# A change to a kernel

A Trainium2 kernel in Tile. Each change is traced through the code before it is run; then its result is given, and at the end why.

## The inputs

From the reference program:

~~~python
D_MODEL = 1024
BATCH = 1
SEQ = 1024
DEPTH = 1
DEC_BATCH = 8
DEC_SEQ = 4
PAST_LEN = 8192
PAGE_SIZE = 128
D_MIX = D_MODEL
D_SSD = D_MIX // 2
SSD_HEAD_DIM = 64
SSD_HEADS = D_SSD // SSD_HEAD_DIM
SSD_GROUPS = 2
SSD_STATE = 128
SSD_CONV_W = 4
SSD_CHUNK = 128
SSD_CONV_DIM = D_SSD + 2 * SSD_GROUPS * SSD_STATE
D_S5 = D_MIX - D_SSD
S5_CH = 16
S5_GROUPS = D_S5 // S5_CH
S5_STATE = 64
S5_DT_MIN = 0.001
S5_DT_MAX = 0.1
SSD_DT_MIN = 0.001
SSD_DT_MAX = 0.1
D_FF = -(-8 * D_MODEL // (3 * 256)) * 256
IN_PROJ = D_SSD + SSD_CONV_DIM + SSD_HEADS + D_S5
N_ADA = 6
EPS = 1e-6
kernel_name = "hymba_ssd_s5_adaln_decode_step"
~~~

The reference program's inputs, by name, type and shape:

~~~text
x_prompt: float32 [1, 1024, 1024]
x_sample: float32 [8, 4, 1024]
c_prompt: float32 [1, 1024]
c_sample: float32 [8, 1024]
state_ssd: float32 [1, 8, 8, 64, 128]
state_conv: float32 [1, 8, 3, 1024]
state_s5_re: float32 [1, 8, 32, 64]
state_s5_im: float32 [1, 8, 32, 64]
w_ada: float32 [1, 1024, 6144]
b_ada: float32 [1, 6144]
norm1_g: float32 [1, 1024]
w_in: float32 [1, 1024, 2056]
conv_w: float32 [1, 4, 1024]
conv_b: float32 [1, 1024]
ssd_dt_bias: float32 [1, 8]
ssd_A_log: float32 [1, 8]
ssd_D: float32 [1, 8]
ssd_norm_g: float32 [1, 512]
s5_A_re: float32 [1, 32, 64]
s5_A_im: float32 [1, 32, 64]
s5_log_step: float32 [1, 32]
s5_B_re: float32 [1, 32, 64, 16]
s5_B_im: float32 [1, 32, 64, 16]
s5_C_re: float32 [1, 32, 16, 64]
s5_C_im: float32 [1, 32, 16, 64]
s5_D: float32 [1, 512]
w_glu: float32 [1, 512, 512]
b_glu: float32 [1, 512]
w_out: float32 [1, 1024, 1024]
norm2_g: float32 [1, 1024]
w_ffn_gate: float32 [1, 1024, 2816]
w_ffn_up: float32 [1, 1024, 2816]
w_ffn_down: float32 [1, 2816, 1024]
w_ada_f: float32 [1024, 2048]
b_ada_f: float32 [2048]
normf_g: float32 [1024]
~~~

## The kernel

This version passes the check below. Parts that the changes do not touch are left out, as marked.

~~~python
import numpy as np
import concourse.bass as bass
from concourse import mybir
F32 = mybir.dt.float32
F32R = mybir.dt.float32r
I32 = mybir.dt.int32
AF = mybir.ActivationFunctionType
ALU = mybir.AluOpType
# ... lines 9 to 16 stand in the diff
               ("mgt", 128), ("dmask", 16), ("same", 8), ("scmask", 64)):
    CST[_n] = (_o, _w)
    _o += _w
    if _n == "msgt":
        CST1 = _o
# ... lines 22 to 34 left out
MAN = {mybir.EngineType.PE}
MAN0 = {mybir.EngineType.PE, mybir.EngineType.DVE, mybir.EngineType.Activation, mybir.EngineType.Pool}
def build(tc, nc, A, O):
    V, S, G, T, SY = nc.vector, nc.scalar, nc.gpsimd, nc.tensor, nc.sync
    mult, add, sub = ALU.mult, ALU.add, ALU.subtract
    uid = [0]
    def nm(p):
        uid[0] += 1
        return f"{p}_{uid[0]}"
    stack = []
    def pool(name, side="left", **k):
        p = tc.tile_pool(name=name, bufs=k.pop("bufs", 1), side=side, **k)
        h = p.__enter__()
        stack.append((name, p))
        return h
    def close(name):
        for i in range(len(stack) - 1, -1, -1):
            if stack[i][0] == name:
                stack.pop(i)[1].__exit__(None, None, None)
                return
    cp = pool("const")
    st = pool("stream")
    ub = pool("ub")
# ... lines 58 to 65 left out
    drp = pool("dram", space=DRAM)
# ... lines 67 to 69 left out
    def dma(o, i):
        if anchor[0] is None:
            return SY.dma_start(o, i)
        with tc.issue_after(anchor[0].ins):
            return SY.dma_start(o, i)
    def tl(p, shape, tag, dt=F32, bufs=1):
        return p.tile(shape, dt, tag=tag, name=nm(tag), bufs=bufs)
    def ps(shape=(128, 512)):
        return phase["pool"].tile(list(shape), F32, tag="ps", name=nm("ps"), bufs=phase["ps"])
    def psm():
        return phase["pool"].tile([128, 512], F32, tag="mm", name=nm("mm"), bufs=phase["mm"])
    def tt(e, o, a, b, op):
        e.tensor_tensor(o, a, b, op)
    def ts(o, a, s1, s2=None, o0=mult, o1=add, e=None):
        if s2 is None:
            (e or V).tensor_scalar(o, a, s1, None, o0)
        else:
            (e or V).tensor_scalar(o, a, s1, s2, o0, o1)
    def stt(o, a, s, b, o0, o1):
        V.scalar_tensor_tensor(o, a, s, b, o0, o1)
    def act(o, a, f, bias=0.0, scale=1.0):
        S.activation(o, a, f, bias=bias, scale=scale)
    def mm(o, l, r, start=True, stop=True):
        T.matmul(o, l, r, start=start, stop=stop)
# ... lines 94 to 97 left out
    C = {n: cst[:, o:o + w] if o < CST1 else cst2[:, o - CST1:o - CST1 + w] for n, (o, w) in CST.items()}
    P = {n: par[:, o:o + w] if o < PAR1 else par2[:, o - PAR1:o - PAR1 + w] for n, (o, w) in PAR.items()}
    ones = tl(cp, [128, 128], "ones")
    V.memset(ones, 1.0)
    ident = C["ident"]
    c1 = tl(cp, [128, 64], "c1")
    cs = tl(cp, [128, 8, 32], "cs")
    mod = tl(cp, [128, 64, 9], "mod")
    def raw_tile():
        return tl(st, [128, 2048], "raw", bufs=2)
    def split_h(raw, h, e, to=None):
        hi, lo = to or [tl(st, [128, 1024], t, F32R, bufs=2) for t in ("wh", "wl")]
        r = raw[:, 1024 * h:1024 * h + 1024]
        act(hi, r, AF.Copy)
        tt(e, lo, r, hi.bitcast(F32), sub)
        return hi, lo
    def split_w(raw, lo_eng):
        return [split_h(raw, h, lo_eng[h] if type(lo_eng) is tuple else lo_eng) for h in range(2)]
    def pair(src, lo_eng=G):
        raw = raw_tile()
        dma(raw, src)
        return split_w(raw, lo_eng)
    def group(o, wk, rk, mid=None):
        n = len(wk)
        for s in range(3):
            for k in range(n):
                if mid and n * s + k in mid:
                    mid[n * s + k]()
                w = wk[k][1 if s == 2 else 0]
                r = rk[k][1 if s == 1 else 0]
                mm(o, w, r, start=(s == 0 and k == 0), stop=(s == 2 and k == n - 1))
    def ada_load(m0, n, p, tag, bufs):
        raw = tl(p, [128, 1024 * n], tag, bufs=bufs).rearrange("p (k c) -> p k c", k=8)
        ld = dma(raw, A["w_ada"][m0 // 2].rearrange("p (k c) -> p k c", c=256)[:, :, 128 * (m0 % 2):128 * (m0 % 2 + n)])
        return raw, ld
    def ada_mm(raw, n, pt="pa"):
        pa = pap.tile([128, 512], F32, tag=pt, name=nm("pa"), bufs=1)
# ... lines 135 to 152 left out
    def ada(m0, n, p, tag, bufs, pt="pa"):
        raw, ld = ada_load(m0, n, p, tag, bufs)
        ada_fin(m0, n, *ada_mm(raw, n, pt))
        return ld
    ada_next = [16]
    def ada_more(n):
        for _ in range(n):
            if ada_next[0] < 64:
                ada(ada_next[0], 1, st, "arw", 1)
                ada_next[0] += 1
    ada_raw = [None]
    ada_open = [None]
    def ada_a():
        m = ada_next[0]
        if ada_raw[0] is not None:
            ada_open[0] = (m, 1) + ada_mm(ada_raw[0], 1)
            m = ada_next[0] = m + 1
        ada_raw[0] = ada_load(m, 1, st, "arw", 1)[0] if m < 64 else None
    def ada_b():
        ada_fin(*ada_open[0])
# ... lines 173 to 182 stand in the diff
        if table:
            act(t, ms, AF.Sqrt)
            V.reciprocal(y, t)
        else:
            V.tensor_scalar(it, ms.bitcast(I32), 1, None, ALU.logical_shift_right)
            yield
            V.tensor_scalar(it, it, -1, 0x5F3759DF, mult, add)
            yield
        for r in (2,) if table else range(3):
# ... lines 192 to 197 left out
    def root_table(src):
        dm = tl(cp, [128, 1], "dm")
        act(dm, src, AF.Square)
        act(dm, dm, AF.Sqrt)
    def nbt(pt="nb"):
        return pap.tile([128, 512], F32, tag=pt, name=nm("nb"), bufs=1)
    def rstd(accs, w, pt, table=False):
        p1, rs, n, steps = rstd_steps(accs, w, pt, table)
        for _ in steps:
            pass
        return p1, rs, n
    def rstd_steps(accs, w, pt, table=False):
        p1 = nbt(pt)
# ... lines 211 to 215 left out
        rs = tl(cp, [128, 4], "rs", bufs=2)[:, 0:n]
        return p1, rs, n, rsqrt_steps(rs, p1[:, 384:384 + 2 * n].rearrange("p (c z) -> p c z", z=2)[:, :, 0], n,
                                      1.0 / 1024, table)
    def spread(p1, rs, n):
        for c in range(n):
            mm(p1[:, 128 * c:128 * c + 128], rs[:, c:c + 1].to_broadcast([128, 128]), ident)
        return p1
    def norm_mod(b, k, d, x, rstd, ia, ib, w):
        wp = w if b < 2 else 256
        stt(d[:, 0:wp], x[:, 0:wp], mod[:, ia + k, 0:1], rstd[:, 0:wp], mult, mult)
        if b == 2:
            a = mod[:, ia + k, 1:9].unsqueeze(2).to_broadcast([128, 8, 4])
            bb = mod[:, ib + k, 1:9].unsqueeze(2).to_broadcast([128, 8, 4])
            dv = d[:, 256:288].rearrange("p (b l) -> p b l", l=4)
# ... lines 230 to 232 left out
    def bias_hl(b, k, d, ib, hi, lo, w, full, e):
        wp = w if b < 2 else 256
# ... lines 235 to 242 left out
    def sq_acc(acc, src, w, first, e, p=None, bufs=2):
# ... lines 244 to 251 left out
    def ub_tiles(b):
        w = BL[b][1]
        return (tl(ub, [128, 8, w], f"uh{b}", F32R), tl(ub, [128, 8, w], f"ul{b}", F32R))
# ... lines 255 to 260 left out
        raw = tl(xp, [128, 2048], "araw", bufs=3).rearrange("p (k c) -> p k c", k=8)
# ... lines 262 to 268 left out
        c0, w = BL[b]
# ... lines 270 to 303 left out
        c0, w = BL[b]
# ... lines 305 to 308 left out
        wp = BL[b][1] if b < 2 else 256
# ... lines 310 to 322 left out
    og = {}
    def u_mm(b, k):
        w = BL[b][1]
        for hh, p in ((0, 0), (0, 2), (1, 0), (1, 2), (0, 1), (1, 1)):
# ... lines 327 to 335 left out
        c0, w = BL[b]
# ... lines 337 to 347 left out
        rs = tl(cp, [128, 9], "rs", bufs=2)[:, 0:3 * n]
# ... lines 349 to 356 left out
        rb = tl(xp, [128, w], f"rb{b}")
        act(rb, PQ[b][:, 0:w], AF.Copy)
        RB.append(rb)
        og[1, b] = ps()
    def warm(n):
        for _ in range(n):
            mm(og[0, 2][:, 0:128], ones, ones)
    def wk8(w):
        return [(w[0][:, 128 * k:128 * k + 128], w[1][:, 128 * k:128 * k + 128]) for k in range(8)]
# ... lines 366 to 371 left out
    U = [ub_tiles(b) for b in range(3)]
    dtraw = tl(cp, [128, 9, 8], "dtraw")
    with tc.manual_schedule(engines=MAN0):
# ... lines 375 to 387 left out
        rs = stat_r(0, 2)
# ... lines 389 to 422 left out
        rs = stat_r(2, 1)
# ... lines 424 to 463 left out
    og = [og[hh, b] for hh in range(2) for b in range(3)]
    ws = pair(A["w_in"][1], V)
# ... lines 466 to 485 left out
    tmp = tl(st, [128, 1024], "arw")
# ... lines 487 to 514 left out
    p1 = nbt("pa")
# ... lines 516 to 529 left out
    ta, tb, tn = s16("ta"), s16("tb"), s16("tn")
# ... lines 531 to 547 left out
    step, mag, th = s16("step"), s16("mag"), s16("th")
# ... lines 549 to 585 left out
    def cmul(e, ore, oim, ar, ai, br, bi, t1, t2, conj=False):
# ... lines 587 to 655 left out
        t0 = 4 * q
# ... lines 657 to 689 left out
        for g2 in range(2):
# ... lines 691 to 696 left out
        ks = tl(s5, [128, 240], "ks")
# ... lines 698 to 719 left out
        t0 = 4 * q
# ... lines 721 to 735 left out
        t1, t2 = tl(s5, sq3, "tp1"), tl(s5, sq3, "tp2")
        g2 = tl(s5, [128, 2, 4, 128], "g2", bufs=2)
# ... lines 738 to 815 left out
        for b, (c0, wd) in enumerate(BL):
# ... lines 817 to 831 left out
    ws = pair(A["w_in"][2], G)
# ... lines 833 to 842 left out
    for i in range(4):
        ws = pair(A["w_in"][4 + i], G)
        for h in range(2):
            xst = conv_tile((4, 5, 6, 7, 0, 1, 2, 3)[2 * i + h], ws[h])
            ada_more(2)
    dma(O["convp"], convp)
    dma(O["convs"], convs)
    close("s5")
# ... lines 851 to 859 stand in the diff
    def z_unit(h, b):
        c0, wd = BL[b]
        o = in_group(ws[h], b)
        act(yT[:, 2 + h, c0:c0 + wd], o[:, 0:wd], AF.Copy)
    ST = {}
    def ct(c, shape, tag, bufs):
        if c == 8:
            return tl(sd, shape, tag + "8")
        return tl(sd, shape, tag, bufs=bufs)
# ... lines 869 to 888 left out
    def ssd_a(c):
# ... lines 890 to 911 left out
        rows = [slice(0, n)] if c < 8 else [slice(32 * j, 32 * j + 32) for j in range(4)]
# ... lines 913 to 1014 left out
    def smp_state(q, js):
# ... lines 1016 to 1018 left out
        for g in range(2):
            for j in js:
                r = slice(32 * j, 32 * j + 32)
                mm(pst[j][:, 256 * g:256 * g + 256], Bm[r, g],
                   s["Xd"][r, 4 * g:4 * g + 4].rearrange("p h q -> p (h q)"))
        for j in js:
# ... lines 1025 to 1051 stand in the diff
    ts(bg2, P["b_glu"], 0.5)
# ... lines 1053 to 1073 stand in the diff
            for i in range(2):
                sq_acc(acc, yT[:, 2 * g + i, c0:c0 + w], w, i == 0, V)
            GN[b].append(acc)
    def gn_stat(b):
        p1 = nbt()
        for g in range(2):
            for c in range(3):
                i = 6 * g + 2 * c
                mm(p1[:, 384 + i:385 + i], GN[b][g][:, 128 * c:128 * c + 128], ones[:, 0:1])
        rs = tl(gl, [128, 6], "grs", bufs=2)
# ... lines 1084 to 1102 stand in the diff
    PG, PV = [G] * 4, [G, V, G, V]
    with tc.manual_schedule(engines=MAN):
        ada_a()
        glu_load(0)
        z_unit(0, 0)
# ... lines 1108 to 1114 left out
        dma(yT[:, 0:2, :], zd.rearrange("m p t -> p m t"))
        smp_load(0)
        ssd_a(1)
        h = ssd_b(0, None)
        ssd_a(8)
        smp_out(0)
# ... lines 1121 to 1126 stand in the diff
        glu_in(0)
        ssd_yd(8)
        h = ssd_b(1, h)
        ssd_a(2)
        ssd_r(3, PV)
        glu_in(1)
        ada_a()
        ada_b()
# ... lines 1135 to 1168 left out
        gn_out(0, 0)
        h = ssd_b(5, h)
        gn_sq(1)
        glus(wg, 2)
        gn_out(0, 1)
        glus(wg, 2)
        ada_a()
        ssd_a(7)
# ... lines 1177 to 1192 stand in the diff
    ada_more(40 - ada_next[0])
    close("sd")
# ... lines 1195 to 1494 stand in the diff
            s5p=(128, 2, 16), s5s=(128, 2, 16, 8))
def pack(I):
    f = np.float32
    I = {k: np.asarray(v) for k, v in I.items()}
    A = {}
    x = np.concatenate([I["x_prompt"][0], I["x_sample"].reshape(32, 1024)], 0)
    A["xT"] = x.T.reshape(8, 128, 1056)
    wa = np.concatenate([I["w_ada"][0], I["w_ada_f"]], 1)
    A["w_ada"] = wa.reshape(8, 128, 32, 256).transpose(2, 1, 0, 3).reshape(32, 128, 2048)
    def tiles(w, kt):
        n = w.shape[1] // 128
        t = w.reshape(kt, 128, n, 128).transpose(2, 1, 0, 3).reshape(n, 128, kt * 128)
        return t
    def pairs(t):
        n = t.shape[0] // 2
        return t.reshape(n, 2, 128, t.shape[2]).transpose(0, 2, 1, 3).reshape(n, 128, -1)
    wi = I["w_in"][0]
    wt = np.concatenate([wi[:, 1544:2056], wi[:, 0:512], wi[:, 1024:1536], wi[:, 512:1024]], 1)
    A["w_in"] = pairs(tiles(wt, 8))
    wd = np.zeros((1024, 32), f)
# ... lines 1515 to 1529 stand in the diff
        a = a.reshape(16, 2, 64, *r)
        return np.moveaxis(a, 0, 2).reshape(128, 16, *r)
    A["s5bc"] = np.stack([gp(I["s5_B_re"][0]), gp(I["s5_B_im"][0]),
                          gp(I["s5_C_re"][0].transpose(0, 2, 1)), gp(I["s5_C_im"][0].transpose(0, 2, 1))], 1)
    A["s5v"] = np.concatenate([gp(I["s5_A_re"][0]), gp(I["s5_A_im"][0]),
                               gp(np.broadcast_to(I["s5_log_step"][0][:, None], (32, 64)))], 1)
    def col(v):
        return v.reshape(-1, 128).T
# ... lines 1538 to 1577 left out
def unpack(R):
    y = R["yT"].reshape(1024, 1056).T
    yp = np.ascontiguousarray(y[:1024]).reshape(1, 1024, 1024)
# ... lines 1581 to 1592 left out
    return tuple(np.ascontiguousarray(a) for a in o)
def kernel(**inputs):
# ... lines 1595 to 1599 left out
    A = {n: nc.dram_tensor(n, a.shape, F32, kind="ExternalInput").ap() for n, a in arrays.items()}
    O = {n: nc.dram_tensor(n, s, F32, kind="ExternalOutput").ap() for n, s in OUTS.items()}
# ... lines 1602 to 1605 left out
~~~

## The check

Each version is built for the chip and then run in the instruction-level simulator with its race detector on. The run must end, and the outputs must be finite and agree with the reference within bounds. A version can fail by a data race, a semaphore race, a deadlock, NaN or inf, wrong values, a read of memory that it has not written, or a refusal by the build. The simulator fills memory that was never written with NaN and refuses most reads of bytes that still belong to an earlier tile. Tile gives a tile its slot at its first write; tiles of one tag take their slots in the order in which the code first writes them, while other ready work may be reordered; a deadlock over slots is found when the kernel is built.

## Change 1, to the kernel above

~~~diff
--- before.py
+++ after.py
@@ -9,8 +9,8 @@
 PSUM = bass.MemoryType.PSUM
 DRAM = bass.MemoryType.DRAM
 BL = ((0, 384), (384, 384), (768, 288))
-NF = 22
-GROUPS = (4, 4, 4, 3, 3, 4)
+NB = 264
+NP = 11
 CST = {}
 _o = 0
 for _n, _w in (("ident", 128), ("mle", 128), ("sel", 9), ("smq", 2), ("msle", 32), ("msgt", 32),
@@ -173,10 +173,10 @@
     def rsqrt(o, ssq, n, scale, table=False):
         for _ in rsqrt_steps(o, ssq, n, scale, table):
             pass
-    def rsqrt_steps(o, ssq, n, scale, table=False):
-        ms = tl(cp, [128, 9], "rq_m", bufs=2)[:, 0:n]
-        t = tl(cp, [128, 9], "rq_t", bufs=2)[:, 0:n]
-        it = tl(cp, [128, 9], "rq_i", I32, bufs=2)[:, 0:n]
+    def rsqrt_steps(o, ssq, n, scale, table=False, rows=128):
+        ms = tl(cp, [128, 9], "rq_m", bufs=2)[0:rows, 0:n]
+        t = tl(cp, [128, 9], "rq_t", bufs=2)[0:rows, 0:n]
+        it = tl(cp, [128, 9], "rq_i", I32, bufs=2)[0:rows, 0:n]
         ts(ms, ssq, scale, 1e-6, mult, add)
         yield
         y = it.bitcast(F32)
@@ -851,9 +851,9 @@
     close("s5c")
     close("cv")
     psum_phase("2", 2, 4)
-    yp = pool("yp")
+    yp = pool("yp", side="right")
     yT = tl(yp, [128, 4, 1056], "yT")
-    gl = pool("gl")
+    gl = pool("gl", side="right")
     sd = pool("sd", side="right")
     xadv = xad.rearrange("m p t -> p m t")
     ws = pair(A["w_in"][3], G)
@@ -1025,27 +1025,29 @@
             hb = HS.pop(4 * q + j)
             tt(V, hb, hb, pst[j], add)
             dma(O["ssds"][4 * q + j], hb)
-    MX = [ub_tiles(b) for b in range(3)]
-    def natural(gq, b):
-        n = 48 if b < 2 else 32
-        return gq[:, :, 8 + 48 * b:8 + 48 * b + n].rearrange("p i n -> p n i")
+    MXT = {}
+    def mix_tiles():
+        close("ub")
+        mxp = pool("mx")
+        for h in range(2):
+            for k in range(8):
+                for n in range(2):
+                    MXT[h, k, n] = tl(mxp, [128, 528], f"m{h}{k}{n}", F32R)
+        return mxp
+    def mx(h, k, b):
+        return MXT[h, k, b // 2][:, NB * (b % 2):NB * (b % 2) + NB]
     def glu_load(q):
         GQ[q] = tl(gl, [128, 8, 136], "gq")
         dma(GQ[q], ygd[128 * q:128 * q + 128])
     GQ = {}
     def glu_in(q):
         gq = GQ.pop(q)
-        for b in range(3):
-            wp = 384 if b < 2 else 256
-            mh, ml_ = MX[b]
-            parts = [(natural(gq, b), slice(0, wp), 8)]
-            if b == 2:
-                parts.append((gq[:, 0:4, 0:8].rearrange("p l n -> p n l"), slice(256, 288), 4))
-            for src, sl, r in parts:
-                hi = mh[:, q, sl].rearrange("p (n r) -> p n r", r=r)
-                lo = ml_[:, q, sl].rearrange("p (n r) -> p n r", r=r)
-                act(hi, src, AF.Copy)
-                tt(G, lo, src, hi.bitcast(F32), sub)
+        for n, c0, c1, part in ((0, 0, 528, gq[:, :, 8:74]), (1, 0, 496, gq[:, :, 74:136]),
+                                (1, 496, 528, gq[:, 0:4, 0:8])):
+            src = part.rearrange("p i n -> p n i")
+            hi, lo = (MXT[h, q, n][:, c0:c1].rearrange("p (n r) -> p n r", r=src.shape[2]) for h in range(2))
+            act(hi, src, AF.Copy)
+            tt(G, lo, src, hi.bitcast(F32), sub)
         if q < 3:
             glu_load(q + 1)
     bg2 = tl(cp, [128, 4], "bg2")
@@ -1053,21 +1055,20 @@
     def glu_unit(wg, m, b):
         wv = [(wg[m // 2][0][:, 512 * (m % 2) + 128 * k:512 * (m % 2) + 128 * k + 128],
                wg[m // 2][1][:, 512 * (m % 2) + 128 * k:512 * (m % 2) + 128 * k + 128]) for k in range(4)]
-        c0, w = BL[b]
-        mh, ml_ = MX[b]
+        w = NB
         o = psm()
-        group(o[:, 0:w], wv, [(mh[:, k, :], ml_[:, k, :]) for k in range(4)])
+        group(o[:, 0:w], wv, [(mx(0, k, b), mx(1, k, b)) for k in range(4)])
         sg = tl(gl, [128, 384], "sg", bufs=2)[:, 0:w]
         act(sg, o[:, 0:w], AF.Tanh, bias=bg2[:, m:m + 1], scale=0.5)
         act(sg, sg, AF.Copy, 0.5, 0.5)
         gf = tl(gl, [128, 384], "gf", bufs=2)[:, 0:w]
-        tt(V, gf, mh[:, m, :].bitcast(F32), ml_[:, m, :].bitcast(F32), add)
+        tt(V, gf, mx(0, m, b).bitcast(F32), mx(1, m, b).bitcast(F32), add)
         tt(V, gf, gf, sg, mult)
-        act(mh[:, 4 + m, :], gf, AF.Copy)
-        tt(G, ml_[:, 4 + m, :], gf, mh[:, 4 + m, :].bitcast(F32), sub)
+        act(mx(0, 4 + m, b), gf, AF.Copy)
+        tt(G, mx(1, 4 + m, b), gf, mx(0, 4 + m, b).bitcast(F32), sub)
     GN = {}
     def gn_sq(b):
-        c0, w = BL[b]
+        c0, w = NB * b, NB
         GN[b] = []
         for g in range(2):
             acc = tl(gl, [128, 384], "gac", bufs=2)
@@ -1084,19 +1085,19 @@
         rsqrt(rs, p1[:, 384:396].rearrange("p (c z) -> p c z", z=2)[:, :, 0], 6, 1.0 / 256)
         GN[b] = rs
     def gn_out(b, g):
-        c0, w = BL[b]
-        mh, ml_ = MX[b]
+        c0, w = NB * b, NB
         rs = GN[b]
         pb = nbt()
         for c in range(3):
-            mm(pb[:, 128 * c:128 * c + 128], rs[:, 3 * g + c:3 * g + c + 1].to_broadcast([128, 128]), ident)
+            n = min(128, w - 128 * c)
+            mm(pb[:, 128 * c:128 * c + n], rs[:, 3 * g + c:3 * g + c + 1].to_broadcast([128, 128]), ident[:, 0:n])
         for i in range(2):
             m = 2 * g + i
             gf = tl(gl, [128, 384], "gf", bufs=2)[:, 0:w]
             stt(gf, yT[:, m, c0:c0 + w], P["norm_g"][:, m:m + 1], pb[:, 0:w], mult, mult)
-            act(mh[:, m, :], gf, AF.Copy)
-            tt(G, ml_[:, m, :], gf, mh[:, m, :].bitcast(F32), sub)
-    GU = [(m, b) for b in range(3) for m in range(4)]
+            act(mx(0, m, b), gf, AF.Copy)
+            tt(G, mx(1, m, b), gf, mx(0, m, b).bitcast(F32), sub)
+    GU = [(m, b) for b in range(4) for m in range(4)]
     def glus(wg, n):
         for _ in range(n):
             glu_unit(wg, *GU.pop(0))
@@ -1121,6 +1122,7 @@
         z_unit(1, 1)
         ssd_r(2, PV)
         z_unit(1, 2)
+        mxp = mix_tiles()
         wg = pair(A["w_glu"])
         act(yT[:, 2:4, :], yT[:, 2:4, :], AF.Silu)
         y_gate(0, HS.pop("Ec"))
@@ -1177,16 +1179,22 @@
         gn_stat(1)
         ada_b()
         h = ssd_b(6, h)
+        gn_sq(2)
         ada_a()
         glus(wg, 4)
         ada_b()
         h = ssd_b(7, h)
+        gn_sq(3)
+        gn_stat(2)
         gn_out(1, 1)
         gn_out(1, 0)
-    gn_sq(2)
-    gn_stat(2)
-    gn_out(2, 0)
-    gn_out(2, 1)
+        glus(wg, 2)
+        gn_stat(3)
+        gn_out(2, 0)
+        gn_out(2, 1)
+        glus(wg, 2)
+        gn_out(3, 0)
+        gn_out(3, 1)
     dma(O["ssdp"], h)
     ada_next[0] += 1
     ada_fin(ada_next[0] - 1, 1, *ada_mm(ada_raw[0], 1))
@@ -1195,300 +1203,393 @@
     close("gl")
     close("yp")
     psum_phase("3", 6, 0)
-    x2p = pool("x2", side="right")
-    x2 = tl(x2p, [128, 8, 1056], "x2")
-    acc2 = [tl(x2p, [128, 384], "acc2", bufs=4) for b in range(3)]
-    def residual(o, m, b, ig, c0=None, w=None):
-        if c0 is None:
-            c0, w = BL[b]
-        wp = w if b < 2 else 256
-        d = x2[:, m, c0:c0 + wp]
-        stt(d, o[:, 0:wp], mod[:, ig + m, 0:1], d, mult, add)
-        if b == 2:
-            tmp = tl(x2p, [128, 8, 4], "rtmp", bufs=2)
-            tt(V, tmp, o[:, 256:288].rearrange("p (b l) -> p b l", l=4),
-               mod[:, ig + m, 1:9].unsqueeze(2).to_broadcast([128, 8, 4]), mult)
-            ds_ = x2[:, m, 1024:1056].rearrange("p (b l) -> p b l", l=4)
+    vb0 = pool("vb0")
+    x2p1 = pool("x2p1")
+    x2p0 = pool("x2p0")
+    hpA = pool("hpA", side="right")
+    x2 = [tl(p, [128, 8, 528], "x2") for p in (x2p0, x2p1)]
+    acc2 = [tl(x2p1, [128, NB], f"acc{b}") for b in range(4)]
+    x2d = drp.tile([128, 8, 1056], F32, tag="x2d", name="x2d")
+    hd = {(p, n): drp.tile([128, NB * NP], F32, tag=f"hd{p}{n}", name=f"hd{p}{n}") for p in range(1, 8) for n in range(2)}
+    wd = [drp.tile([4, 128, 128 * NP], F32, tag=f"wd{q}", name=f"wd{q}") for q in range(4)]
+    def residual(o, m, b):
+        n, c0 = b // 2, NB * (b % 2)
+        wp = NB if b < 3 else 232
+        d = x2[n][:, m, c0:c0 + wp]
+        stt(d, o[:, 0:wp], mod[:, 16 + m, 0:1], d, mult, add)
+        if b == 3:
+            tmp = tl(x2p1, [128, 8, 4], "rtmp", bufs=2)
+            tt(V, tmp, o[:, 232:264].rearrange("p (b l) -> p b l", l=4),
+               mod[:, 16 + m, 1:9].unsqueeze(2).to_broadcast([128, 8, 4]), mult)
+            ds_ = x2[1][:, m, 496:528].rearrange("p (b l) -> p b l", l=4)
             tt(V, ds_, ds_, tmp, add)
-    def out_group(w, m, b):
-        c0, wd = BL[b]
+    def square(acc, src, first):
+        if first:
+            act(acc, src, AF.Square)
+        else:
+            sq = tl(cp, [128, 384], "sq", bufs=2)[:, 0:NB]
+            act(sq, src, AF.Square)
+            tt(V, acc, acc, sq, add)
+    def out_group(w, m, b, mid=None):
         o = psm()
-        group(o[:, 0:wd], wk8(w), [(MX[b][0][:, k, :], MX[b][1][:, k, :]) for k in range(8)])
-        residual(o, m, b, 16)
-        sq_acc(acc2[b], x2[:, m, c0:c0 + wd], wd, m == 0, V)
-    hp = pool("hp")
-    VV = []
-    def norm2_a(b, k):
-        c0, w = BL[b]
-        if k % 2 == 0:
-            N2[b, k // 2] = tl(hp, [128, 1056], ("hh", "hl")[k // 2 % 2], F32, bufs=5)
-        t = N2[b, k // 2][:, 384 * (k % 2):384 * (k % 2) + w]
-        norm_mod(b, k, t, x2[:, k, c0:c0 + w], Q[b], 32, 24, w)
-    def norm2(b, k):
-        c0, w = BL[b]
-        if k == 0:
-            VV.append(ub_tiles(b))
-        for j in range(k + 2 if k else 0, min(k + 2, 7) + 1):
-            norm2_a(b, j)
-        t = N2[b, k // 2][:, 384 * (k % 2):384 * (k % 2) + w]
-        bias_hl(b, k, t, 24, VV[b][0][:, k, :], VV[b][1][:, k, :], w, b == 2 or k % 4 != 3, G)
-    def gate_mm(w, b, mid=None):
-        o = psm()
-        group(o[:, 0:BL[b][1]], wk8(w), [(VV[b][0][:, k, :], VV[b][1][:, k, :]) for k in range(8)], mid)
-        return o
-    def gated(og, ou, hh_, hl_, b):
-        c0, w = BL[b]
-        sg = tl(hp, [128, 384], "sgt", bufs=2)[:, 0:w]
-        act(sg, og[:, 0:w], AF.Silu)
-        tt(V, sg, sg, ou[:, 0:w], mult)
-        act(hh_[:, c0:c0 + w], sg, AF.Copy)
-        tt(V, hl_[:, c0:c0 + w], sg, hh_[:, c0:c0 + w].bitcast(F32), sub)
-    N2 = {}
-    Q = [None] * 3
+        group(o[:, 0:NB], wk8(w), [(mx(0, k, b), mx(1, k, b)) for k in range(8)], mid)
+        residual(o, m, b)
+        n = b // 2
+        square(acc2[b], x2[n][:, m, NB * (b % 2):NB * (b % 2) + NB], m == 0)
+        if b % 2:
+            dma(x2d[:, m, 528 * n:528 * n + 528], x2[n][:, m, :])
+    def stat(accs, p1, i, table):
+        for e, acc in enumerate(accs):
+            for c in range(3):
+                q = i + 6 * e + 2 * c
+                mm(p1[0:88, q:q + 1], acc[:, 88 * c:88 * c + 88], ones[:, 0:1])
+        n = 3 * len(accs)
+        rs = tl(cp, [128, 9], "rs", bufs=2)[0:88, 0:n]
+        return rs, rsqrt_steps(rs, p1[0:88, i:i + 2 * n].rearrange("p (c z) -> p c z", z=2)[:, :, 0], n, 1.0 / 1024, table, 88)
+    def flat(rs, e, pb):
+        for c in range(3):
+            mm(pb[:, 88 * c:88 * c + 88], rs[:, 3 * e + c:3 * e + c + 1].to_broadcast([88, 128]), ident[0:88, 0:88])
+    PL = [[(mxp, f"m{h}{k}{n}") for k in range(8) for h in range(2)] for n in range(2)]
+    PL[0] = [(vb0, f"v{i}") for i in range(12)] + PL[0]
+    PLACE = {}
+    VF = [{}, {}]
+    def place(at, dt=F32R):
+        return at[0].tile([128, 2, NB], dt, tag=at[1], name=nm(at[1]), bufs=1)
+    def norm2(n, rb):
+        x = x2[n]
+        wp = 528 if n == 0 else 496
+        for kh in range(2):
+            for e in range(2):
+                d = x[:, 4 * kh:4 * kh + 4, NB * e:NB * e + NB]
+                tt(V, d, d, rb[e][:, 0:NB].unsqueeze(1).to_broadcast([128, 4, NB]), mult)
+            for k in range(4 * kh, 4 * kh + 4):
+                d = x[:, k, 0:wp]
+                if k % 2:
+                    act(d, d, AF.Identity, bias=mod[:, 24 + k, 0:1], scale=mod[:, 32 + k, 0:1])
+                else:
+                    ts(d, d, mod[:, 32 + k, 0:1], mod[:, 24 + k, 0:1])
+            if n:
+                dv = x[:, 4 * kh:4 * kh + 4, 496:528].rearrange("p k (b l) -> p k b l", l=4)
+                for q, op in ((32, mult), (24, add)):
+                    tt(V, dv, dv, mod[:, q + 4 * kh:q + 4 * kh + 4, 1:9].unsqueeze(3).to_broadcast([128, 4, 8, 4]), op)
+        b11, b12, b21, b22 = (x[:, 4 * kh:4 * kh + 4, NB * e:NB * e + NB] for kh in range(2) for e in range(2))
+        def form(p, src, e):
+            PLACE[n, p] = PL[n][0:4]
+            del PL[n][0:4]
+            VF[n][p] = []
+            for h in range(2):
+                s = src[:, 2 * h:2 * h + 2]
+                hi, lo = (place(PLACE[n, p][2 * h + i]) for i in range(2))
+                act(hi, s, AF.Copy)
+                tt(e, lo, s, hi.bitcast(F32), sub)
+                VF[n][p] += [(hi[:, i], lo[:, i]) for i in range(2)]
+        form(1, b11, V)
+        tt(V, b11, b12, b11, sub)
+        tt(V, b12, b22, b12, sub)
+        form(3, b22, G)
+        tt(V, b22, b22, b11, sub)
+        form(6, b22, V)
+        form(5, b11, G)
+        form(2, b21, V)
+        form(7, b12, G)
+        tt(V, b21, b21, b22, sub)
+        form(4, b21, V)
+    ORD = (1, 6, 5, 2, 7, 4, 3)
+    OPEN = (1, 6, 5, 4)
+    BANK = {1: 1, 2: 1, 6: 6, 7: 6, 5: 5, 3: 5, 4: 4}
+    WS = [(st, "wh", 2), (st, "wl", 2), (st, "wh", 2), (st, "wl", 2), (hpA, "wf", 1)]
+    wsi = [0]
+    def wslot():
+        p, t, n = WS[wsi[0] % len(WS)]
+        wsi[0] += 1
+        return tl(p, [128, 1024], t, F32R, bufs=n)
+    def product(o, wv, xv, first, mid=None):
+        n = len(wv)
+        for s in range(3):
+            for k in range(n):
+                if mid and n * s + k in mid:
+                    mid[n * s + k]()
+                T.matmul(o, wv[k][1 if s == 2 else 0], xv[k][1 if s == 1 else 0], start=first and s == 0 and k == 0,
+                         stop=(s == 2 and k == n - 1), skip_group_check=True)
+    def gu_forms(j, mat):
+        raw = raw_tile()
+        dma(raw, A["w_gu"][j, mat])
+        a11, a12, a21, a22 = (raw[:, 512 * q:512 * q + 512] for q in range(4))
+        sm = tl(st, [128, 1024], "arw")
+        a, c = sm[:, 0:512], sm[:, 512:1024]
+        F = {}
+        def form(p, src):
+            t = wslot()
+            hi, lo = t[:, 0:512], t[:, 512:1024]
+            act(hi, src, AF.Copy)
+            tt(G, lo, src, hi.bitcast(F32), sub)
+            F[p] = [(hi[:, 128 * k:128 * k + 128], lo[:, 128 * k:128 * k + 128]) for k in range(4)]
+        form(1, a11)
+        tt(V, a, a21, a22, add)
+        tt(V, c, a, a11, sub)
+        form(6, c)
+        form(5, a)
+        form(2, a12)
+        tt(V, a, a11, a21, sub)
+        form(7, a)
+        form(4, a22)
+        tt(V, c, a12, c, sub)
+        form(3, c)
+        return F
+    HB = [{}, {}]
+    def gt(p, t, n):
+        return tl(p, [128, NB], f"{t}{n}")
+    def hid(j, p, n, t):
+        dma(hd[p, n][:, NB * j:NB * j + NB], t)
+    def post(j, mat, p, n):
+        s = HB[n]
+        o = s[BANK[p]][:, 0:NB]
+        q = "gu"[mat]
+        if p == 1:
+            s["X"] = gt(hpA, q + "x", n)
+            act(s["X"], o, AF.Copy)
+        elif p == 6:
+            s["U"] = gt(hpA, q + "u", n)
+            tt(V, s["U"], s["X"], o, add)
+        elif p == 2:
+            if mat == 0:
+                s["h11"] = gt(hpA, "g1", n)
+                act(s["h11"], o, AF.Silu)
+            else:
+                tt(V, s["h11"], s["h11"], o, mult)
+                hid(j, 1, n, s["h11"])
+        elif p == 7:
+            tt(V, s["X"], s["X"], o, add)
+            e = gt(hpA, "g2" if mat == 0 else "ue", n)
+            tt(V, e, s["X"], s[5][:, 0:NB], add)
+            if mat == 0:
+                s["h22"] = e
+                act(e, e, AF.Silu)
+            else:
+                tt(V, s["h22"], s["h22"], e, mult)
+                hid(j, 3, n, s["h22"])
+        elif p == 4:
+            x = s["X"]
+            tt(V, x, x, o, add)
+            if mat == 0:
+                s["h21"] = x
+                act(x, x, AF.Silu)
+            else:
+                tt(V, s["h21"], s["h21"], x, mult)
+                hid(j, 2, n, s["h21"])
+        elif p == 3:
+            u = s["U"]
+            tt(V, u, u, o, add)
+            if mat == 0:
+                s["h12"] = u
+                act(u, u, AF.Silu)
+                return
+            h11, h12, h21, h22 = (s[t] for t in ("h11", "h12", "h21", "h22"))
+            tt(V, h12, h12, u, mult)
+            t1, t2, t4 = (gt(hpB, t, n) for t in ("ta", "tb", "tc"))
+            tt(G, t1, h12, h11, sub)
+            hid(j, 5, n, t1)
+            tt(G, h12, h22, h12, sub)
+            hid(j, 7, n, h12)
+            tt(G, t2, h22, t1, sub)
+            hid(j, 6, n, t2)
+            tt(G, t4, h21, t2, sub)
+            hid(j, 4, n, t4)
+    def gu(j, mat, ns, F, mids={}):
+        for p in ORD:
+            for n in ns:
+                if p in OPEN:
+                    HB[n][p] = psm()
+                product(HB[n][BANK[p]][:, 0:NB], F[p], VF[n][p], p in OPEN, mids.get((p, n)))
+                post(j, mat, p, n)
+    def dn_sums(j):
+        raw = raw_tile()
+        dma(raw.rearrange("p (q c) -> p q c", q=16), A["w_dn"].rearrange("q p c -> p q c")[:, :, 128 * j:128 * j + 128])
+        a11, a12, a21, a22 = (raw[:, 512 * q:512 * q + 512] for q in range(4))
+        sm = tl(st, [128, 1024], "arw")
+        a, c = sm[:, 0:512], sm[:, 512:1024]
+        tt(V, a, a21, a22, add)
+        tt(V, c, a, a11, sub)
+        tt(V, a21, a11, a21, sub)
+        tt(V, a12, a12, c, sub)
+        for q, t in enumerate((a, c, a21, a12)):
+            dma(wd[q].rearrange("m p c -> p m c")[:, :, 128 * j:128 * j + 128], t.rearrange("p (m c) -> p m c", m=4))
     anchor[0] = xst
-    for i in range(4):
-        ws = pair(A["w_out"][i])
-        for hh in range(2):
-            dma(x2[:, 2 * i + hh, :], A["xT"][2 * i + hh])
-        if i < 3:
-            for b in range(3):
-                for hh in range(2):
-                    out_group(ws[hh], 2 * i + hh, b)
-    raw = raw_tile()
-    dma(raw, A["w_gu"][0])
-    with tc.manual_schedule(engines=MAN0):
-        hh_ = tl(hp, [128, 1056], "hh", F32R, bufs=5)
-        hl_ = tl(hp, [128, 1056], "hl", F32R, bufs=5)
-        def stat(b):
-            Q[b] = rstd_steps([acc2[b]], BL[b][1], ("nb", "pa")[b % 2], True)
-        def step(b, n):
-            for _ in range(n):
-                next(Q[b][3], None) if type(Q[b]) is tuple else 0
-        def flat(b):
-            Q[b] = spread(*Q[b][:3])
-        def last(hh, b, mid=None):
-            o = psm()
-            group(o[:, 0:BL[b][1]], wk8(ws[hh]), [(MX[b][0][:, k, :], MX[b][1][:, k, :]) for k in range(8)], mid)
-            return o
-        def sqr(hh, b):
-            c0, wd = BL[b]
-            SQ[b] = tl(cp, [128, 384], "sq", bufs=2)
-            act(SQ[b][:, 0:wd], x2[:, 6 + hh, c0:c0 + wd], AF.Square)
-        def addsq(b):
-            wd = BL[b][1]
-            tt(V, acc2[b][:, 0:wd], acc2[b][:, 0:wd], SQ[b][:, 0:wd], add)
-        def res(o, hh, b):
-            residual(o, 6 + hh, b, 16)
-        SQ = {}
-        root_table(x2[:, 0, 0:1])
-        o = last(0, 0)
-        res(o, 0, 0)
-        sqr(0, 0)
-        addsq(0)
-        o = last(1, 0)
-        res(o, 1, 0)
-        sqr(1, 0)
-        addsq(0)
-        oa = last(0, 1, {13: lambda: (stat(0), step(0, 99)), 20: lambda: flat(0)})
-        ob = last(1, 1, {})
-        wgt = split_h(raw, 0, G, [tl(hp, [128, 1056], t, F32R, bufs=5)[:, 0:1024] for t in ("hh", "hl")])
-        norm2(0, 0)
-        res(oa, 0, 1)
-        sqr(0, 1)
-        norm2(0, 1)
-        addsq(1)
-        norm2(0, 2)
-        norm2(0, 3)
-        res(ob, 1, 1)
-        sqr(1, 1)
-        norm2(0, 4)
-        addsq(1)
-        oc = last(0, 2, {20: lambda: stat(1)})
-        norm2(0, 5)
-        step(1, 2)
-        wup = split_h(raw, 1, G)
-        0
-        norm2(0, 6)
-        step(1, 99)
-        od = last(1, 2, {8: lambda: flat(1)})
-        0
-        res(oc, 0, 2)
-        sqr(0, 2)
-        norm2(0, 7)
-        0
-        addsq(2)
-        og = gate_mm(wgt, 0)
-        norm2(1, 0)
-        norm2(1, 1)
-        res(od, 1, 2)
-        sqr(1, 2)
-        norm2(1, 2)
-        addsq(2)
-        ou = gate_mm(wup, 0, {8: lambda: stat(2)})
-        norm2(1, 3)
-        norm2(1, 4)
-        norm2(1, 5)
-        step(2, 2)
-        norm2(1, 6)
-        step(2, 99)
-        norm2(1, 7)
-        gated(og, ou, hh_, hl_, 0)
-        og = gate_mm(wgt, 1, {8: lambda: flat(2)})
-        ou = gate_mm(wup, 1)
-        for k in range(0, 8):
-            norm2(2, k)
-        gated(og, ou, hh_, hl_, 1)
-        og = gate_mm(wgt, 2)
-        ou = gate_mm(wup, 2)
-        gated(og, ou, hh_, hl_, 2)
-    yTv = O["yT"].rearrange("k p t -> p k t")
-    def final_mul(k, pb, rb, c0, w, on_g):
-        d = x2[:, k, c0:c0 + w]
-        if on_g:
-            tt(G, d, d, rb, mult)
-        else:
-            tt(V, d, d, pb[:, 0:w], mult)
-    def final_add(b, k, c0, w, on_v, nd):
-        wp = w if b < 2 else 256
-        d = x2[:, k, c0:c0 + w]
-        if on_v:
-            ts(d[:, 0:wp], d[:, 0:wp], mod[:, 56 + k, 0:1], mod[:, 48 + k, 0:1])
-        else:
-            act(d[:, 0:wp], d[:, 0:wp], AF.Identity, bias=mod[:, 48 + k, 0:1], scale=mod[:, 56 + k, 0:1])
-        if b == 2:
-            dv = d[:, 256:288].rearrange("p (b l) -> p b l", l=4)
-            for q, op in ((56, mult), (48, add)):
-                tt(V, dv, dv, mod[:, q + k, 1:9].unsqueeze(2).to_broadcast([128, 8, 4]), op)
-        if k % nd == nd - 1:
-            ks = slice(k + 1 - nd, k + 1)
-            dma(yTv[:, ks, c0:c0 + w], x2[:, ks, c0:c0 + w])
-    f0 = 0
-    for gi, gn in enumerate(GROUPS):
-        last = gi == len(GROUPS) - 1
-        hts = []
-        for f in range(f0, f0 + gn):
-            if f:
-                wgt, wup = pair(A["w_gu"][f])
-                hh_ = tl(hp, [128, 1056], "hh", F32R, bufs=5)
-                hl_ = tl(hp, [128, 1056], "hl", F32R, bufs=5)
-                for b in range(3):
-                    og = gate_mm(wgt, b)
-                    ou = gate_mm(wup, b)
-                    gated(og, ou, hh_, hl_, b)
-            hts.append((hh_, hl_))
-            ada_more(2 if f < 4 else 1)
-        f0 += gn
-        if last:
-            root_table(hts[-1][0][:, 1055:1056].bitcast(F32))
-            ws = []
-            spare = [t.rearrange("p k t -> p (k t)") for t in ub_tiles(0)]
-            for i in range(2):
-                raw = raw_tile()
-                dma(raw, A[f"w_dn{gi}"][:, 2048 * i:2048 * i + 2048])
-                for hh in range(2):
-                    q = 2 * i + hh
-                    if q < 2:
-                        hi, lo = (tl(st, [128, 1024], t, F32R, bufs=2) for t in ("wh", "wl"))
-                    else:
-                        hi, lo = (t[:, 1024 * (q - 2):1024 * (q - 2) + 1024] for t in spare)
-                    r = raw[:, 1024 * hh:1024 * hh + 1024]
-                    act(hi, r, AF.Copy)
-                    tt(G, lo, r, hi.bitcast(F32), sub)
-                    ws.append((hi, lo))
-            pieces = ((0, 0, 512), (2, 768, 288), (1, 512, 256))
-            on_g = ((0, 2, 4, 6, 7,), (0, 2, 4, 6, 7,), (1, 4, 6,))
-            on_v = ((), (2, 6,), (3, 5, 7,))
-            pend, nrm = None, {}
-            sqt = tl(ub, [128, 8, 384], "uh1").rearrange("p k t -> p (k t)").rearrange("p (m t) -> p m t", t=512)
-            acct = tl(ub, [128, 8, 384], "ul1").rearrange("p k t -> p (k t)").rearrange("p (m t) -> p m t", t=512)
-            rbt = tl(ub, [128, 8, 288], "uh2").rearrange("p k t -> p (k t)")
-            def norm_a():
-                i, accs, w = pend
-                nrm[i] = rstd(accs, w, ("nb", "pa")[i % 2], True)
-            def norm_b():
-                i, accs, w = pend
-                pb = spread(*nrm[i])
-                rb = rbt[:, 512 * i:512 * i + w]
-                act(rb, pb[:, 0:w], AF.Copy)
-                nrm[i] = pb, rb
-            def norm_m(k):
-                i, accs, w = pend
-                final_mul(k, *nrm[i], pieces[i][1], w, k in on_g[i])
-            def norm_o(k):
-                i, accs, w = pend
-                final_add(*pieces[i][:1], k, *pieces[i][1:], k in on_v[i], (1, 1, 2)[i])
-            with tc.manual_schedule(engines=MAN0):
-                for i, (b, c0, w) in enumerate(pieces):
-                    accs = [acct[:, 2 * i + e] for e in range(2)]
-                    adds = []
-                    hk = ((0, 2), (2, 4), (3, 5))[i]
-                    for m in range(8):
-                        wv = []
-                        for k in range(gn):
-                            q, o_ = divmod(128 * (gn * m + k), 1024)
-                            wv.append((ws[q][0][:, o_:o_ + 128], ws[q][1][:, o_:o_ + 128]))
-                        o = psm()
-                        group(o[:, 0:w], wv, [(x[0][:, c0:c0 + w], x[1][:, c0:c0 + w]) for x in hts])
-                        if pend and m == hk[0]:
-                            norm_a()
-                        if pend and m == hk[1]:
-                            norm_b()
-                        residual(o, m, b, 40, c0, w)
-                        xm = x2[:, m, c0:c0 + w]
-                        if m < 2:
-                            if w % 128:
-                                V.memset(accs[m][:, w:384], 0.0)
-                            act(accs[m][:, 0:w], xm, AF.Square)
-                        elif i == 2 and m >= 6:
-                            accs.append(sqt[:, m - 2])
-                            act(accs[-1][:, 0:w], xm, AF.Square)
-                        else:
-                            act(sqt[:, m - 2, 0:w], xm, AF.Square)
-                            adds.append((V if m % 2 else G, accs[m % 2][:, 0:w], sqt[:, m - 2, 0:w]))
-                        while len(adds) > (2 if m < 7 else 0):
-                            e, a, q = adds.pop(0)
-                            tt(e, a, a, q, add)
-                        if pend:
-                            for k in range(8):
-                                if ((9, 9, 9, 9, 9, 9, 9, 9), (4, 4, 4, 5, 5, 6, 6, 7), (5, 5, 6, 6, 7, 7, 9, 9))[i][k] == m:
-                                    norm_m(k)
-                            for k in range(8):
-                                if ((9, 9, 9, 9, 9, 9, 9, 9), (5, 5, 6, 6, 6, 7, 7, 7), (6, 6, 7, 7, 9, 9, 9, 9))[i][k] == m:
-                                    norm_o(k)
-                    if i == 2:
-                        for k in range(8):
-                            if ((9, 9, 9, 9, 9, 9, 9, 9), (4, 4, 4, 5, 5, 6, 6, 7), (5, 5, 6, 6, 7, 7, 9, 9))[i][k] > 7:
-                                norm_m(k)
-                        for k in (4, 5, 6, 7)[:0]:
-                            norm_o(k)
-                        old, pend = pend, (i, accs, w)
-                        norm_a()
-                        pend = old
-                        for k in (4, 5, 6, 7)[0:]:
-                            norm_o(k)
-                    pend = (i, accs, w)
-                norm_b()
-                for k in range(8):
-                    norm_m(k)
-                for k in (0, 1, 2, 3, 4, 5, 6, 7):
-                    norm_o(k)
-            break
+    Q = {}
+    with tc.manual_schedule(engines=MAN):
         for i in range(4):
+            ws = pair(A["w_out"][i])
+            for hh in range(2):
+                for n in range(2):
+                    dma(x2[n][:, 2 * i + hh, :], A["xT"][2 * i + hh][:, 528 * n:528 * n + 528])
+            if i < 3:
+                for b in range(4):
+                    for hh in range(2):
+                        out_group(ws[hh], 2 * i + hh, b)
+        root_table(x2[0][:, 0, 0:1])
+        def q_stat(n, table):
+            rb = [nbt("nb"), nbt("pa")]
+            rs, steps = stat(acc2[2 * n:2 * n + 2], rb[0], 384, table)
+            for _ in steps:
+                pass
+            Q[n] = rs, rb
+        def q_flat(n):
+            rs, rb = Q[n]
+            for e in range(2):
+                flat(rs, e, rb[e])
+            norm2(n, rb)
+        for b in range(2):
+            for hh in range(2):
+                out_group(ws[hh], 6 + hh, b)
+        out_group(ws[0], 6, 2, {22: lambda: q_stat(0, True)})
+        out_group(ws[1], 7, 2)
+        out_group(ws[0], 6, 3, {4: lambda: q_flat(0)})
+        out_group(ws[1], 7, 3)
+        close("x2p0")
+        vb1 = pool("vb1", side="right")
+        PL[1] += [(vb1, f"w{i}") for i in range(12)]
+        F = gu_forms(0, 0)
+        gu(0, 0, (0,), F, {(5, 0): {0: lambda: q_stat(1, False)}, (7, 0): {0: lambda: q_flat(1)}})
+        close("x2p1")
+        hpB = pool("hpB")
+        gu(0, 1, (0,), gu_forms(0, 1))
+        WS += [(hpB, "wg", 2)] * 2
+        for mat in range(2):
+            gu(0, mat, (1,), gu_forms(0, mat))
+        for j in range(1, NP):
+            for mat in range(2):
+                gu(j, mat, (0, 1), gu_forms(j, mat))
+            dn_sums(j - 1)
+            if j == NP - 1:
+                dn_sums(j)
+        DS = [at for p in (1, 6, 5, 4, 3) for n in range(2) for at in PLACE[n, p]]
+        dsi = [0]
+        RT = {}
+        for ab, q in (((1, 2), 2), ((1, 1), 2), ((2, 1), 7), ((2, 2), 7)):
+            for n in range(2):
+                at = PLACE[(0 if ab in ((1, 2), (2, 1)) else 1), q]
+                RT[ab + (n,)] = [place(at[2 * n + i], F32) for i in range(2)]
+        def tok(p, n):
+            out = []
+            for jj in range(6):
+                w = min(2, NP - 2 * jj)
+                hi, lo = (place(DS[(dsi[0] + i) % len(DS)]) for i in range(2))
+                dsi[0] += 2
+                t = tl(hpB, [128, 2, NB], "ts", bufs=4)[:, 0:w]
+                dma(t, hd[p, n][:, 528 * jj:528 * jj + NB * w].rearrange("p (w c) -> p w c", w=w))
+                act(hi[:, 0:w], t, AF.Copy)
+                tt(V, lo[:, 0:w], t, hi[:, 0:w].bitcast(F32), sub)
+                out += [(hi[:, i], lo[:, i]) for i in range(w)]
+            return out
+        def dn_form(p, mp, spare=False):
             raw = raw_tile()
-            dma(raw[:, 0:256 * gn], A[f"w_dn{gi}"][i])
-            hi = tl(st, [128, 1024], "wh", F32R, bufs=2)
-            lo = tl(st, [128, 1024], "wl", F32R, bufs=2)
-            act(hi[:, 0:256 * gn], raw[:, 0:256 * gn], AF.Copy)
-            tt(G, lo[:, 0:256 * gn], raw[:, 0:256 * gn], hi[:, 0:256 * gn].bitcast(F32), sub)
-            for hh in range(2):
-                m = 2 * i + hh
-                off = 128 * gn * hh
-                wv = [(hi[:, off + 128 * k:off + 128 * k + 128], lo[:, off + 128 * k:off + 128 * k + 128])
-                      for k in range(gn)]
-                for b, (c0, w) in enumerate(BL):
-                    o = psm()
-                    group(o[:, 0:w], wv, [(x[0][:, c0:c0 + w], x[1][:, c0:c0 + w]) for x in hts])
-                    residual(o, m, b, 40)
+            dma(raw[:, 0:128 * NP], {1: A["w_dn"][mp], 2: A["w_dn"][4 + mp], 4: A["w_dn"][12 + mp],
+                                     5: wd[0][mp], 6: wd[1][mp], 7: wd[2][mp], 3: wd[3][mp]}[p])
+            if spare:
+                parts = []
+                for c0 in range(0, 128 * NP, 512):
+                    hl = [place(DS[(dsi[0] + i) % len(DS)]).rearrange("p a c -> p (a c)") for i in range(2)]
+                    dsi[0] += 2
+                    w = min(512, 128 * NP - c0)
+                    parts.append((c0, w, hl[0][:, 0:w], hl[1][:, 0:w]))
+            else:
+                t0, t1, t2 = wslot(), wslot(), wslot()
+                parts = (0, 1024, t0, t1), (1024, 384, t2[:, 0:384], t2[:, 512:896])
+            out = []
+            for c0, w, hi, lo in parts:
+                act(hi, raw[:, c0:c0 + w], AF.Copy)
+                tt(G, lo, raw[:, c0:c0 + w], hi.bitcast(F32), sub)
+                out += [(hi[:, c:c + 128], lo[:, c:c + 128]) for c in range(0, w, 128)]
+            return out
+        accF = {}
+        xsi = [0]
+        def total(a, e, n, mp):
+            m, b = 2 * mp + a - 1, 2 * n + e - 1
+            r = RT[a, e, n][mp // 2][:, mp % 2]
+            xs = tl(hpA, [128, NB], ("ux0", "ux1", "uu0", "uu1")[xsi[0] % 4])
+            xsi[0] += 1
+            dma(xs, x2d[:, m, NB * b:NB * b + NB])
+            wp = NB if b < 3 else 232
+            stt(r[:, 0:wp], r[:, 0:wp], mod[:, 40 + m, 0:1], xs[:, 0:wp], mult, add)
+            if b == 3:
+                rv = r[:, 232:264].rearrange("p (b l) -> p b l", l=4)
+                tt(V, rv, rv, mod[:, 40 + m, 1:9].unsqueeze(2).to_broadcast([128, 8, 4]), mult)
+                tt(V, r[:, 232:264], r[:, 232:264], xs[:, 232:264], add)
+            first = b not in accF
+            if first:
+                accF[b] = tl(hpA, [128, NB], ("gx0", "gx1", "gu0", "gu1")[b])
+            square(accF[b], r, first)
+        def dpost(p, mp, n, o):
+            r = {ae: RT[ae + (n,)][mp // 2][:, mp % 2] for ae in ((1, 1), (1, 2), (2, 1), (2, 2))}
+            if p == 1:
+                act(r[1, 2], o, AF.Copy)
+            elif p == 2:
+                tt(V, r[1, 1], r[1, 2], o, add)
+                total(1, 1, n, mp)
+            elif p == 6:
+                tt(V, r[1, 2], r[1, 2], o, add)
+            elif p == 7:
+                tt(V, r[2, 1], r[1, 2], o, add)
+            elif p == 5:
+                tt(V, r[2, 2], r[2, 1], o, add)
+                tt(V, r[1, 2], r[1, 2], o, add)
+                total(2, 2, n, mp)
+            elif p == 3:
+                tt(V, r[1, 2], r[1, 2], o, add)
+                total(1, 2, n, mp)
+            else:
+                tt(V, r[2, 1], r[2, 1], o, add)
+                total(2, 1, n, mp)
+        yTv = O["yT"].rearrange("k p t -> p k t")
+        QF = {}
+        def f_stat(b):
+            p1 = nbt(("nb", "pa")[b // 2])
+            rs, steps = stat([accF[b]], p1, 384, True)
+            for _ in steps:
+                pass
+            QF[b] = rs, p1
+        def f_out(b):
+            rs, p1 = QF[b]
+            flat(rs, 0, p1)
+            n, e = b // 2, b % 2 + 1
+            wp = NB if b < 3 else 232
+            for a in (1, 2):
+                for h in range(2):
+                    t = RT[a, e, n][h]
+                    m0 = 4 * h + a - 1
+                    tt(V, t, t, p1[:, 0:NB].unsqueeze(1).to_broadcast([128, 2, NB]), mult)
+                    for i in range(2):
+                        m = m0 + 2 * i
+                        d = t[:, i, 0:wp]
+                        act(d, d, AF.Identity, bias=mod[:, 48 + m, 0:1], scale=mod[:, 56 + m, 0:1])
+                    if b == 3:
+                        dv = t[:, :, 232:264].rearrange("p k (b l) -> p k b l", l=4)
+                        for q, op in ((56, mult), (48, add)):
+                            tt(V, dv, dv, mod[:, q + m0:q + m0 + 3:2, 1:9].unsqueeze(3).to_broadcast([128, 2, 8, 4]), op)
+                    dma(yTv[:, m0:m0 + 3:2, NB * b:NB * b + NB], t)
+        ada_raw[0] = None
+        ada_a()
+        for p in (1, 2, 6, 7, 5, 3, 4):
+            xt = [tok(p, n) for n in range(2)]
+            last = p == 4
+            if p == 2:
+                root_table(RT[1, 2, 0][0][:, 0, 0:1])
+            wf = {}
+            for i in range(8):
+                mp, n = (i % 4, i // 4) if last else (i // 2, i % 2)
+                if mp not in wf:
+                    wf[mp] = dn_form(p, mp, last and mp > 1)
+                o = psm()[:, 0:NB]
+                mid = {}
+                if ada_next[0] < 64:
+                    mid = {4: ada_a, 20: ada_b}
+                elif last:
+                    mid = {2: {4: lambda: f_stat(1), 28: lambda: f_out(1)}, 3: {4: lambda: f_stat(3), 28: lambda: f_out(3)},
+                           4: {16: lambda: f_stat(0)}, 5: {4: lambda: f_out(0)}}.get(i)
+                product(o, wf[mp], xt[n], True, mid)
+                dpost(p, mp, n, o)
+        f_stat(2)
+        f_out(2)
     for n, p in reversed(stack):
         p.__exit__(None, None, None)
 OUTS = dict(yT=(8, 128, 1056), ssdp=(128, 512), ssds=(8, 128, 512), convp=(128, 8, 3), convs=(128, 8, 8, 3),
@@ -1515,15 +1616,10 @@
     wd[:, 0:8] = wi[:, 1536:1544]
     A["wdt"] = wd.reshape(8, 128, 32).transpose(1, 0, 2)
     A["w_out"] = pairs(tiles(I["w_out"][0], 8))
-    g, u = tiles(I["w_ffn_gate"][0], 8), tiles(I["w_ffn_up"][0], 8)
-    A["w_gu"] = np.concatenate([g, u], 2)
+    A["w_gu"] = np.stack([w.reshape(2, 4, 128, NP, 2, 128).transpose(3, 2, 4, 0, 1, 5).reshape(NP, 128, 2048)
+                          for w in (I["w_ffn_gate"][0], I["w_ffn_up"][0])], 1)
     A["w_glu"] = tiles(I["w_glu"][0], 4).transpose(1, 0, 2).reshape(128, 2048)
-    dn = I["w_ffn_down"][0]
-    f0 = 0
-    for gi, gn in enumerate(GROUPS):
-        t = tiles(dn[128 * f0:128 * (f0 + gn)], gn)
-        A[f"w_dn{gi}"] = pairs(t) if gi < len(GROUPS) - 1 else t.transpose(1, 0, 2).reshape(128, -1)
-        f0 += gn
+    A["w_dn"] = I["w_ffn_down"][0].reshape(NP, 2, 128, 4, 2, 128).transpose(4, 1, 3, 2, 0, 5).reshape(16, 128, 128 * NP)
     A["h0T"] = I["state_ssd"][0].transpose(0, 3, 1, 2).reshape(8, 128, 512)
     def gp(a):
         r = a.shape[2:]
~~~

### Trace

1. Hunks in order.
- Constants: `NF`, `GROUPS` go; `NB = 264`, `NP = 11` come.
- `rsqrt_steps`: a `rows` slice on tags rq_m, rq_t, rq_i.
- `yp`, `gl` move to the right side.
- `MX` becomes `MXT`: 32 tiles [128, 528] in pool `mx`, opened after `close("ub")`.
- `glu_unit`, `gn_sq`, `gn_out`, `GU`: four blocks of 264; schedule gains `gn_sq(2)`, `gn_sq(3)`.
- Phase 3: pools vb0, x2p0, x2p1, hpA, vb1, hpB; DRAM `x2d`, `hd`, `wd`; seven-product FFN; PSUM tags mm (6), nb, pa.
- `pack`: new `w_gu`, `w_dn`.

2. Pool order. Right: yp, gl, sd close as sd, gl, yp. Left: vb0, x2p1, x2p0 open; `close("x2p0")`, then `close("x2p1")`, then hpB. Both are last-in first-out. `close("ub")` needs every left pool opened after it to be closed; lines 58 to 65 are left out.

3. SBUF peak, bytes per partition. mx 32×2112 = 67584; vb0 12×2112 = 25344; x2p1 16896 + 4×1056 + 256 = 21376; x2p0 16896; stream raw 16384 + wh/wl 16384 + arw 4096 = 36864; hpA wf 4096 plus 14 tags ×1056 = 18880. Before `close("x2p0")`: 186944. After it, vb1 adds 25344 and x2p0 frees 16896: 195392. With hpB (6×1056 + 8192 + 8448 = 22976) replacing x2p1: 196992. About 208 KiB is 212992, leaving some 16 KB for `const`, whose `cst` and `par` sizes are left out. The total cannot be formed.

4. Are tail columns defined in the group norm? `gn_stat` reads `GN[b][g][:, 256:384]` with w = 264. The body of `sq_acc` is left out; it was formerly called with w = 288 in front of the same read. `gn_out` at c = 2 has n = 8, writes `pb[:, 256:264]` and reads `pb[:, 0:264]`, all written. Phase 3 uses `88 * c`, 3×88 = 264, matching `acc2` [128, NB]; stats at columns 384 to 394 miss `flat`'s 0 to 263.

5. Order in the mixer. `glu_in` covers 66×8 = 528, 62×8 = 496, 8×4 = 32 columns. `gn_out(b)` overwrites `mx(·, 0..3, b)` after the GLU reads them. Counting back from the end: 2 + 2 units are block 3, `glus(wg, 4)` is block 2, the two `glus(wg, 2)` block 1. `gn_out(2)` and `gn_out(3)` follow their blocks' last units. `gn_sq(2)` needs tokens to 791 (chunk 6) and follows `ssd_b(6)`; `gn_sq(1)` needs 527 and follows `ssd_b(5)`. Tag gac has 2 slots: `gn_sq(2)` fills both, `gn_sq(3)` is written before `gn_stat(2)` releases them. Does it deadlock? `MAN` fixes only PE; between `gn_sq(3)` and `gn_stat(2)` no matmul is printed, so PE reaches `gn_stat(2)` and Tile can hold the `gn_sq(3)` writes back. This closes if `sq_acc` issues no matmul.

6. Forward products. Tokens: S1 = b12−b11, T7 = b22−b12, S2 = b22−S1, form 4 = b21−S2. Weights: a = a21+a22 (5), c = a−a11 (6), a11−a21 (7), a12−c (3). P1+P2 in bank 1 gives h11. X = P1, U = P1+P6. Bank 6 then holds P6+P7, X = P1+P6+P7, e = X+P5 gives h22, X+P4 gives h21 (sign folded into form 4), U+P5+P3 gives h12. This is the Winograd scheme. The Trainium skill, "PSUM — Partial Sum Buffer", allows a synchronised read mid-group and says bits stay set until a `first_mm`; each `psm()` tile has its own bank, so the additions hold.

7. PSUM slots with ns = (0, 1): openings 1a, 1b, 6a, 6b, 5a, 5b take six slots; p = 2 finishes bank 1, so 4a and 4b reuse those. Next call needs the bank-6 slots, released at p = 7. No cycle.

8. Weight slots at j = 0: seven `wslot` over wh(2), wl(2), wf: forms 1, 6, 5, 2, 7 fill five; form 4 waits on form 1's slot, form 3 on form 6's. Both are read early in `ORD`. Under PE order these resolve.

9. `PL[0]`: 12 vb0 places serve forms 1, 3, 6; forms 5, 2, 7, 4 take m??0 tags, whose last readers are `out_group(·, b = 1)`, issued before `q_flat(0)`. `PL[1]`: 16 m??1 tags plus 12 vb1, after `out_group(ws[1], 7, 3)`. Both have 28 places. The `x2d` stores follow both halves (`if b % 2`) and precede `norm2`'s in-place writes by tracked dependency. For n = 0, m = 7 the store is issued at b = 1, before `q_flat(0)`.

10. Down phase slots. DS has 5×2×4 = 40 places; each p takes 24. p = 1 uses 0 to 23; p = 2 uses 24 to 39 and 0 to 7 (p = 1, n = 0 tokens, last read at i = 6). No product of p waits on its own tokens. p = 4 starts at 144 mod 40 = 24 and covers 24 to 39, 0 to 7; spare forms take 8 to 19, p = 3's tokens, already consumed. For the last p, mp = 0 and 1 take six `wslot` of seven and must live to i = 4 and i = 5. `wsi`: 14 before the extension, then 14 + 140 = 168, then 72 = 240; 240 mod 7 = 2 gives wh, wl, wf and wg, wg, wh. Two wh, one wl, one wf, two wg are live, within the buffers; mp 2 and 3 use `spare`.

11. Layout. `w_dn` index is 8·a + 4·jb + mp, rows the 128 partitions; a11, a12, a21, a22 = q 0–3, 4–7, 8–11, 12–15, matching `4 + mp` and `12 + mp`. Output tile m = 2·mp + a − 1 matches the reshape (4, 2, 128). `dpost`: r12 = P1, r11 = P1+P2, r12 += P6, r21 = r12+P7, r22 = r21+P5, r12 += P5+P3, r21 += P4. Correct. `f_out`: m0 = 4h + a − 1, step 2, matches mp = 2h + i. `hd` numbering 1, 2 (h21), 3 (h22) mirrors the forms.

12. `mod` rows. `ada_next` is 43 at `ada_more(40 - ada_next[0])`, which adds nothing. `ada_a()` loads 43; each product finishes one row at step 20, so p = 1, 2, 6 give 43 to 63. First reader: `total(1, 1, n, mp)` at p = 2 reads rows 40, 42, 44 and 46, all written by the end of p = 1. After m = 63 `ada_next` is 64 and `ada_b` still runs in that product's `mid`. Rows 48 to 63 are read only from p = 4 on. `mid` may be None for i = 0, 1, 6, 7; `if mid and` handles it.

13. Finals. b = 1 and 3 are complete after p = 3; b = 0 after i = 3, `f_stat(0)` at i = 4; b = 2 after i = 7. Tag nb: f_stat(1), f_out(1), then f_stat(0); pa likewise; rs has 2 slots. `accF` and `xs` reuse gx/gu/ux/uu, whose FFN tiles are fully read. GpSimd operands are all SBUF. DRAM tiles `hd`, `wd`, `x2d` are pool tiles, so the write-then-read DMAs are ordered by Tile.

14. Weighing. No certain fault follows from the printed lines. Open risks: SBUF room in step 3, pool closing inside `manual_schedule`, the gac order in step 5, accuracy loss of the seven-product form, softened by hi/lo splits. The riskiest new access is the continued accumulation into `HB[n][BANK[p]]` after an engine read, closed by `start=first and s == 0 and k == 0` with `p in OPEN`. A pass is forecast.

Verdict before the run: it passes the check (chance of passing: 66 in 100).

### Result

The version passed the check. It also gave the right result on a Trainium2 chip.

## Why change 1 passed

A near version read memory that it had not written, or went out of bounds:

~~~text
RuntimeError: Attempt to read data for sbuf tensor m020_1586_11987 (id: 1138) accessed memory that's potentially conflicting with
  - m020_489_3822 (line 76, 
~~~

From that version to this one:

~~~diff
--- before.py
+++ after.py
@@ -1573,5 +1573,5 @@
             xt = [tok(p, n) for n in range(2)]
             last = p == 4
-            if p == 1:
+            if p == 2:
                 root_table(RT[1, 2, 0][0][:, 0, 0:1])
             wf = {}
~~~

The weak place is `root_table(RT[1, 2, 0][0][:, 0, 0:1])` in the down-projection loop. `root_table` reads its source with `act(dm, src, AF.Square)`. `RT[1, 2, 0][0]` is `place(at[0], F32)` with `at = PLACE[0, 2]`. `PL[0]` has 12 vb0 places for forms 1, 3 and 6, then four for form 5. Form 2 therefore starts at entry 16, the fifth mx entry, which is h = 0, k = 2: tag `m020`, with one slot.

The tile's first write is `act(r[1, 2], o, AF.Copy)` in `dpost` at p = 1, mp = 0, n = 0, the trip i = 0. With `if p == 2:` the read comes in the code after all eight products of p = 1, and so after that write, and Tile orders the read after it.

The near version has `if p == 1:`, which puts the read ahead of the `for i in range(8)` loop, before any write. The message agrees: `m020_1586_11987` reads memory conflicting with `m020_489_3822`, likely the `MXT[0, 2, 0]` tile made through `tl`.

The rule comes from the check and the message: a tile gets its slot at its first write, and most reads of bytes still belonging to an earlier tile are refused, this one among them. The result `dm` feeds no output, so harm on a chip is doubtful (no chip run of the near version is shown).

The trace in hindsight. The trace missed the closest risk. No step examines `root_table(RT[1, 2, 0][0][:, 0, 0:1])` or its guard `if p == 2:`. Step 11 records `r12 = P1`, the write that makes this read legal, but does not link the two. Steps 6, 7 and 10 (bank accumulation, PSUM slots, `wsi` reaching 240) carried the forecast, and their numbers recount correctly, where step 10's `14 + 140 = 168` is to be read as added to the 14 before it: 14 + 14 + 140 = 168.

Steps 2, 3, 4 and 5 rested on left-out lines: the pools opened after `ub`, the `const` sizes, and the body of `sq_acc`. The pass settles those doubts: SBUF room, pool closing inside `manual_schedule`, the gac order, the tail columns, and the accuracy of the seven products.

To carry over. When a change adds a dummy read, such as an activation-table warm-up, on a tile that reuses an earlier tag, find that tile's first write under its new name. Confirm the read is issued after it, even if the value read is never used.
